# A change to a kernel

A Trainium2 kernel in raw Bass. Each change is traced through the code before it is run; then its result is given, and at the end why.

## The inputs

From the reference program:

~~~python
D_MODEL = 1024
BATCH = 1
SEQ = 1024
DEPTH = 1
N_MEM = 256
D_MIX = D_MODEL
RET_WIDTH = D_MIX // 2
RET_HEADS = 4
RET_HEAD_DIM = RET_WIDTH // RET_HEADS
POOL_WIDTH = D_MIX - RET_WIDTH
POOL_WINDOWS = (2, 4, 8, 16)
POOL_GROUP = POOL_WIDTH // len(POOL_WINDOWS)
IN_COLS = 4 * RET_WIDTH + POOL_WIDTH
CHUNK = 128
ROPE_BASE = 10000.0
XA_HEADS = 4
XA_HEAD_DIM = D_MODEL // XA_HEADS
D_FF = ((8 * D_MODEL // 3 + 255) // 256) * 256
CONV_WIDTH = 3
EPS = 1e-6
DEPTH_2 = 2
N_A_LAYERS = DEPTH_2 // 2
N_B_LAYERS = DEPTH_2 - N_A_LAYERS
HEAD_DIM = 128
GDN_HEADS = D_MODEL // HEAD_DIM
GDN_DK = HEAD_DIM
GDN_DV = HEAD_DIM
GDN_WIDTH = GDN_HEADS * HEAD_DIM
CONV_K = 4
CHUNK_2 = 64
FOX_HEADS = D_MODEL // HEAD_DIM
FOX_WIDTH = FOX_HEADS * HEAD_DIM
Q_BLOCK = 128
_drawn_inputs = setup_inputs
def setup_inputs(seed=0):
    out = dict(first_inputs(seed))
    for name, value in second_inputs(seed + 1).items():
        if name != "x":
            out[name + "_2"] = value
    return out
def setup_inputs(seed=0):
    import zlib
    import numpy as np
    out = dict(_drawn_inputs(seed))
    spreads = {}
    factors = {'ret_gn_g': 5.262,
     'xa_norm_g': 8.0,
     'mem_norm_g': 8.0,
     'ffn_norm_g': 3.037,
     'ffn_conv_b': 6.038,
     'kv_k_norm_2': 3.038,
     'fox_q_norm_2': 4.098}
    for name, (base, spread) in spreads.items():
        noise = np.random.default_rng([zlib.crc32(name.encode()), seed]).standard_normal(out[name].shape)
        drawn = base * np.exp(spread * noise) if base else spread * noise
        out[name] = __import__('jax').numpy.asarray(drawn.astype(out[name].dtype))
    for name, factor in factors.items():
        out[name] = (out[name] * factor).astype(out[name].dtype)
    return out
~~~

## The kernel

This version passes the check below. Parts that the changes do not touch are left out, as marked.

~~~python
import math
from contextlib import ExitStack
import numpy as np
import concourse.bass as bass
from concourse import mybir
F32 = mybir.dt.float32
F32R = mybir.dt.float32r
I32 = mybir.dt.int32
ALU = mybir.AluOpType
ACT = mybir.ActivationFunctionType
AX_X = mybir.AxisListType.X
P = 128
S = 1024
D = 1024
KT = D // P
HALF = 512
NB = S // P
EPS = 1e-6
N_MEM = 256
RET_HEADS, RET_DH = 4, 128
XA_HEADS, XA_DH = 4, 256
# ... lines 22 to 26 left out
GDN_HEADS, GDN_DK = 8, 128
FOX_HEADS, FOX_D = 8, 128
# ... lines 29 to 32 left out
T_RET = 0
# ... lines 34 to 41 left out
T_GDN = T_FF + 2 * PAIRS + 2 * FF_STEPS
T_GO = T_GDN + 4 * GDN_HEADS
T_FOX = T_GO + KT
T_FO = T_FOX + 4 * FOX_HEADS
FO_A = 3
# ... lines 47 to 57 left out
    at = {slab: i for i, slab in enumerate(order + [(m, KT - 1) for m in FINAL])}
# ... lines 59 to 69 left out
FO_TURN, FO_SLABS, FO_GROUPS = half_plan(FO_A)
FO_TILES = (len(FO_SLABS) + KT - 1) // KT
T_END = T_FO + FO_TILES
# ... lines 73 to 77 left out
EV_FOX = EV_GO + KT
EV_FO = EV_FOX + 4 * FOX_HEADS
# ... lines 80 to 92 left out
VEC_COLS = _n
# ... lines 94 to 108 left out
def shape_constants():
    i = np.arange(P)
    row, col = i[:, None], i[None, :]
# ... lines 112 to 122 left out
def build(nc, w_stream, x_t, mem_t, positions, vecs, rows, small_w, pool_w, consts, x_spill, c_rows, out):
    ctx = ExitStack()
    with ctx:
        def sb(name, shape, dt=F32):
            return ctx.enter_context(nc.sbuf_tensor(name, shape, dt))
        def sem(name):
            return ctx.enter_context(nc.semaphore(name))
        raw = [sb(f"w_raw{i}", [P, KT, P]) for i in range(2)]
        whi = [sb(f"w_hi{i}", [P, KT, P], F32R) for i in range(2)]
        wlo = [sb(f"w_lo{i}", [P, KT, P], F32R) for i in range(2)]
        const = sb("const", [P, CONST_COLS])
        vec = sb("vec", [P, VEC_COLS])
# ... lines 135 to 138 left out
        tiny = sb("tiny", [P, 16, 64])
        stat = sb("stat", [P, 32])
# ... lines 141 to 145 left out
        eps, unit_col = sb("eps", [P, 1]), sb("unit_col", [P, 1])
        both_g = sb("both_g", [P, KT])
        sum_w = sb("sum_w", [P, KT, 2])
        hhi = sb("h_hi", [P, KT, S], F32R)
        hlo = sb("h_lo", [P, KT, S], F32R)
# ... lines 151 to 159 left out
        H = sb("head", [P, 4, S])
        N = sb("norm", [P, 4, S])
        with nc.sbuf_tensor("yt", [P, KT, S], F32) as yt:
# ... lines 163 to 190 left out
        B_T, B_W = pool_flat[:, 0:SQ], pool_flat[:, SQ:2 * SQ]
# ... lines 192 to 208 left out
        POOL_U, POOL_B = [X[:, 5 * S + i * W_POOL:5 * S + (i + 1) * W_POOL] for i in range(2)]
        POOL_C, POOLED = Nf[:, 0:W_POOL], Nf[:, W_POOL:W_POOL + S]
        FP = S + 2
        gp = [ctx.enter_context(nc.psum_tensor(f"gemm{i}", [P, S], F32)) for i in range(2)]
        ps = [ctx.enter_context(nc.psum_tensor(f"small{i}", [P, S], F32)) for i in range(2)]
        pa, pb = ps[0][:, :], ps[1][:, :]
# ... lines 215 to 221 left out
        def ck(ap, n):
            return ap[:, n * P:(n + 1) * P]
        def over(ap, n):
            return ap.rearrange("p (a c) -> p a c", a=1).broadcast_to([P, n, P])
        ident, ones, triu = cn("ident"), cn("ones"), cn("triu")
        w_loaded = [sem(f"w_loaded{i}") for i in range(2)]
        vec_loaded, const_loaded = sem("vec_loaded"), sem("const_loaded")
# ... lines 229 to 231 left out
        w_gained, w_hi_done, w_split = sem("w_gained"), sem("w_hi_done"), sem("w_split")
        small_step, small_split = sem("small_step"), sem("small_split")
        eps_set = sem("eps_set")
        pe_slot = sem("pe_slot")
        tile_out, tile_added = sem("tile_out"), sem("tile_added")
        sq_ready, sq_added = sem("sq_ready"), sem("sq_added")
# ... lines 238 to 269 left out
        gd_kdec, v_turned, gd_vb = sem("gd_kdec"), sem("v_turned"), sem("gd_vb")
# ... lines 271 to 273 left out
        ch_ks, ch_r, ch_vn_mm, ch_vn, ch_s_mm, ch_s = (sem("ch_ks"), sem("ch_r"), sem("ch_vn_mm"), sem("ch_vn"),
# ... lines 275 to 277 left out
        share_mm, share_added = sem("share_mm"), sem("share_added")
# ... lines 279 to 283 left out
        RET, GDN, FOX = RET_HEADS, GDN_HEADS, FOX_HEADS
        NMIX, NMEM, NXA, NFF, NFIN, NGDN, NGP, NFOX, NFP = range(9)
# ... lines 286 to 288 left out
        HMIX, HRET, HMEM, HXA, HXO, HFF, HGDN, HGO, HFOX, HFO = range(10)
        Y_GDN, Y_FOX = RET, RET + GDN
        PLANES_ZERO = 32
        F_MM, F_OUT, F_E, F_READY = 2, 2, 2, 1
        C_MM, C_MOVED = 2, 16
# ... lines 294 to 300 stand in the diff
        POOL_AT = (36, 46, 60)
        SUM_PE = 4
# ... lines 303 to 309 stand in the diff
            late = 1 if w == XA_HEADS else 0
            return 1, 10 + late, 13 + late
        def xo_groups(s):
            for (a, first), (b, last) in zip(XO_STEPS, XO_STEPS[1:]):
                if a <= s <= b:
                    return first + (last - first) * (s - a) // (b - a)
# ... lines 316 to 327 left out
            return chain_at(w) + 3 * NB if w else 45
        def beside(w, s):
            return s + RISE.get(w, 0) % 3
# ... lines 331 to 337 stand in the diff
                    if (c == 1 and k == KT - 2 if f is None else k == KT - 1)]
        def rows_of(flat, h):
            return flat.rearrange("(h n) t -> h (n t)", n=NB)[h:h + 1].broadcast_to([P, S])
        def store_rows(engine, flat, src):
            return engine.dma_start(flat.rearrange("(h n) t -> n h t", n=NB), src)
# ... lines 343 to 348 stand in the diff
        def squares(j, k):
            if j == NMIX:
# ... lines 351 to 360 left out
        GDN_TILE = (1, 0, 2, 3)
# ... lines 362 to 365 left out
        def _(sp):
            sp.dma_start(raw[0][:, :, :], w_stream[0]).then_inc(w_loaded[0], 16)
            for k in range(KT):
                if k == 1:
                    sp.dma_start(raw[1][:, :, :], w_stream[1]).then_inc(w_loaded[1], 16)
                sp.dma_start(xres[:, k, :], x_t[k]).then_inc(x_loaded[k], 16)
            def load_pair(i):
                for t in range(2):
                    sp.wait_ge(w_split, 2 * i + t - 1)
                    sp.dma_start(raw[t][:, :, :], w_stream[2 * i + t]).then_inc(w_loaded[t], 16)
# ... lines 376 to 379 left out
            for n in range(T_FOX - T_GDN):
                t, src = T_GDN + n, T_GDN + n
                if t < T_GO:
                    src = T_GDN + n // 4 * 4 + GDN_TILE[n % 4]
                sp.wait_ge(w_split, t - 1)
                sp.dma_start(raw[t % 2][:, :, :], w_stream[src]).then_inc(w_loaded[t % 2], 16)
# ... lines 386 to 405 left out
                if n == 5 or (n % 4 == 2 and 0 < h < GDN):
# ... lines 407 to 412 left out
                    if h:
                        sp.wait_ge(ch_vn_mm, NB * h)
# ... lines 415 to 423 left out
            for n, runs in enumerate(FO_PIECES):
                t = T_FO + n
                sp.wait_ge(w_split, t - 1)
                for e, i, width in runs:
                    sp.dma_start(raw[t % 2][:, e:e + width, :],
                                 w_stream[T_FO + i // KT][:, i % KT:i % KT + width, :]).then_inc(w_loaded[t % 2], 16)
            for k in range(KT):
                sp.wait_ge(tile_added, 3 * KT + k + 1)
                sp.dma_start(out[k][:, half(0)], xres[:, k, half(0)]).then_inc(stored, 16)
        @block.gpsimd
# ... lines 434 to 440 stand in the diff
                nc.gpsimd.tensor_tensor(whi[d][:, :, :], raw[s][:, :, :], unit, ALU.mult).then_inc(w_hi_done, 1)
            def split_slot(t, s, turn, into=None, behind=False):
                d = s if into is None else into
                hi_slot(t, s, turn, d)
                pool.wait_ge(w_hi_done, t + 1)
                if behind:
                    pool.wait_ge(w_split, t)
                nc.gpsimd.tensor_tensor(wlo[d][:, :, :], raw[s][:, :, :], whi[d][:, :, :].bitcast(F32),
# ... lines 449 to 455 stand in the diff
                pool.dma_start(dst, src).then_inc(const_loaded, 16)
            pool.wait_ge(vec_loaded, 16)
            pool.wait_ge(const_loaded, 64)
            fcols = small_raw[:, :, N_AB:N_SMALL]
            gain = vec[:, VEC_AT["kv_g"]:VEC_AT["kv_g"] + KT].rearrange("p (k a) -> p k a", a=1)
            nc.gpsimd.tensor_tensor(fcols, fcols, gain.broadcast_to([P, KT, FOX]), ALU.mult).then_inc(small_step, 1)
            pool.wait_ge(small_step, 1)
            for c, width in ((0, N_AB), (N_AB, FOX)):
                nc.gpsimd.tensor_copy(small_hl[:, :, 2 * c:2 * c + width], small_raw[:, :, c:c + width]).then_inc(small_step, 1)
            pool.wait_ge(small_step, 3)
            for c, width in ((0, N_AB), (N_AB, FOX)):
                nc.gpsimd.tensor_tensor(small_hl[:, :, 2 * c + width:2 * (c + width)], small_raw[:, :, c:c + width],
                                        small_hl[:, :, 2 * c:2 * c + width].bitcast(F32), ALU.subtract).then_inc(small_split, 1)
            def split_pair(i):
                for s in range(2):
                    pool.wait_ge(pe_slot, 2 * i + s - 1)
                    split_slot(2 * i + s, s, i + 1)
# ... lines 473 to 495 left out
            pool.wait_ge(xa_probs, 2 * XA_HEADS - 1)
# ... lines 497 to 511 left out
            def fox_gain(i, j):
                t, s, name = T_FOX + j, j % 2, ("kv_g", "fox_g", "kv_g", "fox_g")[j]
                gain = vec[:, VEC_AT[name]:VEC_AT[name] + KT].rearrange("p (k a) -> p k a", a=1)
                pool.wait_ge(w_loaded[s], 32 * i + 16 * (t // 2 + 1))
                nc.gpsimd.tensor_tensor(raw[s][:, :, :], raw[s][:, :, :], gain.broadcast_to([P, KT, P]),
                                        ALU.mult).then_inc(w_gained, 1)
            def fox_split(i, j):
# ... lines 519 to 521 left out
                nc.gpsimd.tensor_tensor(whi[s][:, :, :], raw[s][:, :, :], unit, ALU.mult).then_inc(w_hi_done, 1)
                pool.wait_ge(w_hi_done, 4 * i + (t + 1))
                nc.gpsimd.tensor_tensor(wlo[s][:, :, :], raw[s][:, :, :], whi[s][:, :, :].bitcast(F32),
                                        ALU.subtract).then_inc(w_split, 1)
# ... lines 526 to 530 left out
            for k in range(KT):
                pool.wait_ge(h_hi_done, KT * HFOX + k + 1)
                nc.gpsimd.tensor_tensor(hlo[:, k, :], xres[:, k, :], hhi[:, k, :].bitcast(F32), ALU.subtract).then_inc(h_lo_done, 1)
# ... lines 534 to 548 left out
        def _(pe):
            mm = nc.tensor.matmul
            def dot3(dst, w_hi, w_lo, a_hi, a_lo, first, last):
                mm(dst, w_hi, a_hi, start=first, stop=False)
                mm(dst, w_hi, a_lo, start=False, stop=False)
                return mm(dst, w_lo, a_hi, start=False, stop=last)
            def gemm_tile(t, b, a_hi, a_lo, width, fresh=None, among=None, s0=0, held=None, frees=False):
                d = b if held is None else held
                pe.wait_ge(w_split, t + 1)
                for k in range(KT):
                    if fresh is not None:
                        pe.wait_ge(h_lo_done, KT * fresh + k + 1)
                    for c in range(0, width, HALF):
                        w = min(HALF, width)
                        last = dot3(gp[b][:, c:c + w], whi[d][:, k, :], wlo[d][:, k, :],
                                    a_hi[:, k, c:c + w], a_lo[:, k, c:c + w], k == 0, k == KT - 1)
                        if k == KT - 1 and c + w == width:
                            last.then_inc(pe_slot, 1)
                        elif frees and c + w == width:
# ... lines 568 to 576 stand in the diff
                        if b and second is not None:
                            pe.wait_ge(*second)
                    for c in range(2):
                        at = slice(c * HALF, (c + 1) * HALF)
                        d = held[b]
                        last = dot3(gp[b][:, at], whi[d][:, k, :], wlo[d][:, k, :], a_hi[:, k, at], a_lo[:, k, at],
                                    k == 0, k == KT - 1)
                        if k == KT - 1 and c:
                            last.then_inc(pe_slot, 1)
                        if among is not None:
                            among(n)
                        n += 1
            def early_group(t0, prod, i, n_k, out):
                m, k, c = i // (2 * n_k), i % (2 * n_k) // 2, i % 2 * HALF
                if k == c == 0:
                    pe.wait_ge(w_split, t0 + m + 1)
# ... lines 593 to 603 left out
            def part_groups(t0, prod, order, ev, lo, hi):
                for i in range(lo, hi):
                    slab, c = i // 2, i % 2 * HALF
                    (m, k), b = order[slab], slab // KT % 2
                    if c == 0:
                        if slab % KT == 0:
                            pe.wait_ge(w_split, t0 + slab // KT + 1)
# ... lines 611 to 617 left out
                    if c and k == KT - 2 and m < PART:
                        last.then_inc(share_mm, 1)
            def last_shares(t0, prod, ev, n):
                pe.wait_ge(w_split, t0 + KT)
                pe.wait_ge(h_lo_done, KT * (prod + 1))
                for f, m in enumerate(FINAL):
# ... lines 624 to 630 left out
                    last.then_inc(pe_slot if f == KT - 1 else share_mm, 1)
            def half_groups(lo, hi):
                for i in range(lo, hi):
# ... lines 634 to 636 left out
                    first = k == 0 or (f is not None and m < FO_A)
                    done = (k == KT - 2) if f is None else (k == KT - 1)
                    if fresh_tile:
                        pe.wait_ge(w_split, T_FO + slab // KT + 1)
                    if f is None:
                        b = m % 2
                        if first and c == 0:
                            pe.wait_ge(tile_out, EV_FO + m - 1)
                    else:
                        b = (FO_A + f) % 2
                        if first and f < 2:
                            pe.wait_ge(tile_out, EV_FO + FO_A + f - 1)
                        if c and first and f < 2:
                            pe.wait_ge(sq_added, SQ_FP + KT - 2)
                        elif first and f >= 2 and FO_TURN[f - 2] < FO_A:
                            pe.wait_ge(share_added, FO_ADDED + FO_A * c + FO_TURN[f - 2] + 1)
                        elif first and f >= 2:
                            pe.wait_ge(tile_out, EV_FO + FO_A + (KT - FO_A) * c + FO_TURN[f - 2] - FO_A + 1)
                    pe.wait_ge(h_lo_done, KT * HFO + (k + 1 if k < KT - 1 else KT + c))
                    head = mm(gp[b][:, at], whi[d][:, e, :], hhi[:, k, at], start=first, stop=False)
                    if fresh_tile and slab:
                        head.then_inc(pe_slot, 1)
                    mm(gp[b][:, at], whi[d][:, e, :], hlo[:, k, at], start=False, stop=False)
                    last = mm(gp[b][:, at], wlo[d][:, e, :], hhi[:, k, at], start=False, stop=done)
                    if i == len(FO_GROUPS) - 1:
                        last.then_inc(pe_slot, 1)
                    elif done and (f is not None or c == 1):
# ... lines 664 to 672 stand in the diff
                for n in range(4 * c, 4 * c + 4):
                    last = nc.tensor.transpose(ck(pa, n), R_TMP[:, n:n + 1].broadcast_to([P, P]), ident)
                last.then_inc(norm_wide, 1)
            def token_sums(dst, src):
                for n in range(NB):
                    last = mm(dst[:, n:n + 1], ck(src, n), ones[:, 0:1], start=True, stop=True)
# ... lines 679 to 683 left out
            def norm_sum(j, width=S):
                pe.wait_ge(sq_added, KT * (j + 1))
                src = N[:, 2, :] if j != NMEM else H[:, 1, 0:N_MEM]
# ... lines 687 to 736 left out
            def ret_among(w):
                def at(s):
                    if w == 0 and s == 36:
                        pe.wait_ge(const_loaded, 64)
                        pe.wait_ge(sq_added, KT * (NMIX + 1))
# ... lines 742 to 749 left out
                    if w == RET and s in POOL_AT:
                        pool_product(POOL_AT.index(s))
                return at
# ... lines 753 to 759 stand in the diff
                    gemm_tile(t, t % 2, hhi, hlo, S, None, among, 16 * j, W_LAUNCH if t == 2 else None, t == T_WOUT - 1)
            def pool_last(s):
                if s == 19:
                    pool_product(3)
            pe.wait_ge(tile_out, T_WOUT - 1)
            for i, (kind, m) in enumerate(MIX_OUT):
# ... lines 766 to 772 left out
                if i == 0:
                    gemm_pair(T_WOUT, hhi, hlo, HRET, pool_last, MIX_HELD[0:2], (tile_out, T_WOUT))
                elif i == 1:
# ... lines 776 to 811 left out
            def xa_among(w):
                def at(s):
                    if w == 0 and s == 14:
                        pe.wait_ge(sq_added, KT * (NXA + 1))
# ... lines 816 to 832 left out
            for w in range(XA_HEADS + 1):
                among = xa_among(w)
# ... lines 835 to 1070 left out
            for w in range(GDN + 1):
                among = gdn_among(w)
# ... lines 1073 to 1180 left out
            for w in range(FOX + 1):
                among = fox_among(w)
                if w == 0:
                    pe.wait_ge(tile_out, EV_FOX)
                    gemm_pair(T_FOX, hhi, hlo, HFOX, among)
                if w < FOX:
                    for j in range(0 if w else 2, 4):
                        t = T_FOX + 4 * w + j
                        pe.wait_ge(tile_out, EV_FOX + 4 * w + j - 1)
                        gemm_tile(t, t % 2, hhi, hlo, S, None, among, 16 * j, frees=t == T_FO - 1)
                else:
# ... lines 1192 to 1201 stand in the diff
            half_spread(1)
        @block.scalar
        def _(act):
# ... lines 1205 to 1211 left out
            def square(j, k, src):
                n = KT * j + k
                if n >= 2:
                    act.wait_ge(sq_added, n - 1)
                A(squares(j, k), src, ACT.Square).then_inc(sq_ready, 1)
            def root(j, width=S):
                act.wait_ge(norm_mm, j + 1)
                dst = N[:, 3, :] if j != NMEM else H[:, 1, N_MEM:2 * N_MEM]
                A(dst, pa[:, 0:width], ACT.Sqrt, bias=eps[:, 0:1], scale=1.0 / D).then_inc(norm_root, 1)
# ... lines 1221 to 1227 left out
            def evac(t, ev, dst, b, func=ACT.Copy, width=S):
                act.wait_ge(pe_slot, t + 1)
                A(dst, gp[b][:, 0:width], func).then_inc(tile_out, 1)
            def part_out(order, lo, hi, n):
                for m in parts_done(order, lo, hi):
                    act.wait_ge(share_mm, (PART + KT - 1) * n + m + 1)
                    A(yt[:, m, :], gp[m % 2][:, :], ACT.Copy).then_inc(tile_out, 1)
            def shares_out(ev, n, norm):
                for f, m in enumerate(FINAL):
                    if f < 2:
                        act.wait_ge(share_mm, (PART + KT - 1) * n + PART + f + 1)
                        A(yt[:, m, :], gp[m % 2][:, :], ACT.Copy).then_inc(tile_out, 1)
# ... lines 1240 to 1243 left out
            def half_square(m, c, f):
                n = SQ_FP + KT * c + f
                act.wait_ge(sq_added, n - 1)
                A(half_squares(c, f), yt[:, m, half(c)], ACT.Square).then_inc(sq_ready, 1)
            def half_out(lo, hi):
                for m, c, f in fo_units(lo, hi):
                    if f is None:
                        act.wait_ge(share_mm, FO_MM + m + 1)
                        A(yt[:, m, :], gp[m % 2][:, :], ACT.Copy).then_inc(tile_out, 1)
                        continue
                    if m < FO_A:
                        act.wait_ge(share_added, FO_ADDED + FO_A * c + m + 1)
# ... lines 1256 to 1263 stand in the diff
            def half_root(c):
                act.wait_ge(norm_mm, NFP + 1 + c)
                A(R_TMP[:, 4 * c:4 * c + 4], pa[:, c * HALF:c * HALF + 4], ACT.Sqrt, bias=eps[:, 0:1],
# ... lines 1267 to 1277 stand in the diff
            act.wait_ge(h_lo_done, KT * (HMIX + 1))
            act.wait_ge(sq_added, KT * (NMIX + 1))
            def ret_tile(h, j):
                t = T_RET + 4 * h + j
                if j < 2:
# ... lines 1283 to 1288 left out
                    A(dst, gp[t % 2][:, :], ACT.Copy)
                    A(SWAPPED[j][0:64, :], gp[t % 2][64:P, :], ACT.Copy)
                    A(SWAPPED[j][64:P, :], gp[t % 2][0:64, :], ACT.Copy).then_inc(tile_out, 1)
                elif j == 2:
# ... lines 1293 to 1312 left out
            for w in range(RET + 1):
                g, h = w - 1, w
                for s in range(65):
                    if h < RET and s in (16, 32, 48, 64):
                        ret_tile(h, s // 16 - 1)
                    if w == 0 and s == 36:
                        act.wait_ge(norm_mm, NMIX + 1)
                        A(R_H, pa[:, 0:NB], ACT.Sqrt, bias=eps[:, 0:1], scale=1.0 / D).then_inc(norm_root, 1)
# ... lines 1321 to 1681 left out
            for w in range(FOX + 1):
                g, h = w - 1, w
                for s in range(65):
                    if w == FOX - 1 and s in range(51, 64, 2):
                        hi_y((s - 51) // 2)
                    if w == 0 and s == 33:
# ... lines 1688 to 1691 left out
                        A(tiny[:, 0:2, :].rearrange("p a (n c) -> p n a c", n=NB),
                          pb[:, 0:2 * NB * FOX].rearrange("p (n a c) -> p n a c", n=NB, a=2), ACT.Copy).then_inc(gates_out, 1)
# ... lines 1694 to 1730 left out
                    if h < FOX and s == 49:
                        act.wait_ge(fx_rstd, 2 * h + 1)
                        A(R_QK, R_QK, ACT.Sqrt, bias=eps[:, 0:1], scale=1.0 / FOX_D).then_inc(fx_root, 1)
                    if h < FOX and s == 62:
# ... lines 1735 to 1745 left out
                                n = min(q + 1 - 4 * r, 4) * P
                                A(X4(5)[:, r * HALF:r * HALF + n], pb[:, 0:n], ACT.Copy).then_inc(fx_pt, 1)
                    if w == FOX:
# ... lines 1749 to 1757 stand in the diff
            half_out(fo_groups(64), len(FO_GROUPS))
            half_root(1)
            for k in range(KT):
# ... lines 1761 to 1764 left out
                act.dma_start(out[k][:, half(1)], xres[:, k, half(1)]).then_inc(stored, 16)
            act.wait_ge(stored, 2 * 16 * KT)
        @block.vector
        def _(dve):
# ... lines 1769 to 1775 left out
            def add_square(j, k, by=1):
                n = KT * j + k
                wide = j != NMEM
                ssq = H[:, 0, :] if j == NXA else N[:, 2, :] if wide else H[:, 1, 0:N_MEM]
                src = squares(j, k)
                dve.wait_ge(sq_ready, n + 1)
                if k == 0:
                    if j:
                        dve.wait_ge(norm_mm, j)
                    V.tensor_copy(ssq, src).then_inc(sq_added, 1)
                else:
                    dve.wait_ge(sq_added, n)
                    V.tensor_tensor(ssq, ssq, src, ALU.add).then_inc(sq_added, by)
# ... lines 1789 to 1793 left out
            def lo_part(p, k, src, dst_hi, dst_lo):
                dve.wait_ge(h_hi_done, KT * p + k + 1)
                V.tensor_tensor(dst_lo[:, k, :], src, dst_hi[:, k, :].bitcast(F32), ALU.subtract).then_inc(h_lo_done, 1)
            def norm_to_h(j, p, c, src, gain, dst_hi, dst_lo):
# ... lines 1798 to 1802 left out
                for k in range(KT):
                    if k >= 2:
                        dve.wait_ge(h_lo_done, KT * p + k - 1)
                    if gain is None:
                        V.tensor_tensor(t(k), src(k), r, ALU.mult).then_inc(norm_scaled, 1)
                    else:
                        V.scalar_tensor_tensor(t(k), src(k), vc(gain, k), r, ALU.mult, ALU.mult).then_inc(norm_scaled, 1)
# ... lines 1810 to 1901 left out
            def pool(j, win):
                W = W_POOL
                dve.wait_ge(tile_out, T_RET + 4 * RET + j + 1)
                src, dst, step = POOL_U, POOL_B, 1
                while step < win:
                    done(V.tensor_tensor(dst[:, PAD:], src[:, PAD:], src[:, PAD - step:W - step], ALU.add))
                    settle()
                    src, dst = dst, (POOL_C if dst is POOL_B else POOL_B)
# ... lines 1910 to 2218 left out
            def block_inverses(h):
# ... lines 2220 to 2240 left out
                for b in (4, 8):
                    n, cube, shape = BLK // (2 * b), b * b * b, [N_BLK, b, b, b]
                    part = B_W[:, 0:n * b * b].rearrange("p (a i j) -> p a i j", i=b, j=b)
# ... lines 2244 to 2275 left out
            def gdn_front(h, s):
# ... lines 2277 to 2284 left out
                if s == (beside(h, 27) if h else 38):
                    dve.wait_ge(rows_in, 16 * (h + 1))
                    for n in range(NB):
                        col = n * GDN + h
# ... lines 2289 to 2319 left out
            def gdn_back(g, w, s):
# ... lines 2321 to 2324 left out
                for l, b in enumerate(LEVELS):
                    at = level_at(w) + LEVEL_SLOTS * l
                    if s == at:
                        dve.wait_ge(inv_x_mm, NL * g + l + 1)
                        if l == NL - 1:
                            V.tensor_copy(XB[64:P, :], pa[64:P, 0:HALF]).then_inc(inv_x, 1)
                            continue
# ... lines 2332 to 2339 left out
                                        ALU.add).then_inc(inv_t, 1)
                if s == values_at(w):
                    dve.wait_ge(v_turned, g + 1)
# ... lines 2343 to 2348 stand in the diff
                at = chain_at(w)
# ... lines 2350 to 2365 stand in the diff
                            V.tensor_copy(state[:, :], pa[:, P:2 * P]).then_inc(ch_s, 1)
                        else:
                            dve.wait_ge(ch_s, u)
                            V.scalar_tensor_tensor(state[:, :], state[:, :], tiny[:, 8, col:col + 1], pa[:, P:2 * P], ALU.mult,
# ... lines 2370 to 2416 left out
            def add_shares(t0, ev, n, norm):
                for f, m in enumerate(FINAL):
                    if f >= 2:
                        if f < KT - 1:
                            dve.wait_ge(share_mm, (PART + KT - 1) * n + PART + f + 1)
# ... lines 2422 to 2452 left out
            def fox_gates():
# ... lines 2454 to 2464 left out
                V.scalar_tensor_tensor(tiny[:, 3, :], tiny[:, 2, :], -1.0, tiny[:, 2, :], ALU.mult, ALU.max).then_inc(gates_e, 1)
                dve.wait_ge(gates_e, F_E + 2)
                V.scalar_tensor_tensor(tiny[:, 11, :], tiny[:, 2, :], 0.0, tiny[:, 3, :], ALU.min, ALU.subtract).then_inc(gates_ready, 1)
# ... lines 2468 to 2480 left out
            def fox_max(g, q):
# ... lines 2482 to 2493 left out
                done(V.tensor_reduce(stat[:, 12 + z:13 + z], sc[:, 0:last + P], AX_X, ALU.max))
                settle()
                V.tensor_scalar(stat[:, 14 + z:15 + z], stat[:, 12 + z:13 + z], -1.0, None, ALU.mult).then_inc(fx_s, 1)
            def fox_rescale(g, q):
                z = 4 * (q % 2)
                dve.wait_ge(fx_exp, NB * g + q + 1)
                if q == 3:
                    V.reciprocal(stat[:, 15 + z:16 + z], stat[:, 15 + z:16 + z]).then_inc(fx_recip, 1)
                    return
                done(V.reciprocal(stat[:, 15 + z:16 + z], stat[:, 15 + z:16 + z]))
                settle()
                p = X4(3 + q % 2)[:, 0:(q + 1) * P]
                V.tensor_scalar(p, p, stat[:, 15 + z:16 + z], None, ALU.mult).then_inc(fx_p, 1)
            def fox_gate(g, f):
                cols = slice(f * HALF, (f + 1) * HALF)
# ... lines 2509 to 2515 stand in the diff
                    dve.wait_ge(norm_mm, NFP)
# ... lines 2517 to 2523 stand in the diff
                        continue
                    if m < FO_A:
                        dve.wait_ge(share_mm, FO_MM + FO_A + KT * c + f + 1)
# ... lines 2527 to 2533 stand in the diff
                V.reciprocal(R_TMP[:, 4 * c:4 * c + 4], R_TMP[:, 4 * c:4 * c + 4]).then_inc(norm_rstd, 1)
            def half_lo(c):
                dve.wait_ge(h_hi_done, KT * HFO + KT + c)
                V.tensor_tensor(hlo[:, KT - 1, half(c)], yt[:, KT - 1, half(c)], hhi[:, KT - 1, half(c)].bitcast(F32),
                                ALU.subtract).then_inc(h_lo_done, 1)
# ... lines 2539 to 2544 stand in the diff
                                       ALU.mult, ALU.mult).then_inc(post_scaled, 1)
            def half_x(c, k):
                dve.wait_ge(post_scaled, KT * (1 + c) + k + 1)
                V.tensor_tensor(xres[:, k, half(c)], xres[:, k, half(c)], pb[:, half(k % 2)], ALU.add).then_inc(tile_added, 1)
# ... lines 2549 to 2555 stand in the diff
                        fox_gates()
                    if w == 0 and s == 49:
                        fox_sums()
                    if h < FOX and s == 64:
# ... lines 2560 to 2564 left out
                        V.tensor_tensor(H[:, 2 + h % 2, :], gp[t % 2][:, :], WIDE_FOX, ALU.mult).then_inc(tile_out, 1)
# ... lines 2566 to 2572 left out
                    if h == FOX:
                        half_adds(fo_groups(s - 1), fo_groups(s))
                        if s in (24, 47):
# ... lines 2576 to 2586 stand in the diff
                            dve.wait_ge(fx_sq, 2 * h + j + 1)
                            if h:
                                dve.wait_ge(fx_wide, h)
# ... lines 2590 to 2608 left out
                    if s == 55:
                        k = H[:, h % 2, :]
                        dve.wait_ge(fx_wide, h + 1)
                        V.scalar_tensor_tensor(k, k, stat[:, 24:25], pa, ALU.mult, ALU.mult).then_inc(fx_qk, 1)
                    if s == 60:
                        fox_max(h, 0)
# ... lines 2615 to 2621 stand in the diff
                if k >= OUT_POOL:
                    half_x(1, k)
def kernel(**inputs):
# ... lines 2625 to 2629 left out
    def by_head(w, order):
        blocks = w.reshape(KT, P, KT, P)
        slabs = np.stack([blocks[k, :, m] for m, k in order + [(m, KT - 1) for m in FINAL]], 1)
# ... lines 2633 to 2652 left out
    vecs = {"mix_g": a["mix_norm_g"], "mem_g": a["mem_norm_g"], "xa_g": a["xa_norm_g"], "ffn_g": a["ffn_norm_g"],
# ... lines 2654 to 2681 left out
~~~

## The check

Each version is built for the chip and then run in the instruction-level simulator with its race detector on. The run must end, and the outputs must be finite and agree with the reference within bounds. A version can fail by a data race, a semaphore race, a deadlock, NaN or inf, wrong values, a read of memory that it has not written, or a refusal by the build. The simulator fills memory that was never written with NaN and refuses most reads of bytes that still belong to an earlier tile.

## Change 1, to the kernel above

~~~diff
--- before.py
+++ after.py
@@ -294,7 +294,7 @@
         MIX_HELD = [0, W_MIXED] + [i % 3 for i in range(2, len(MIX_OUT))]
         XO_EARLY = 2 * 2 * (KT - 2)
         XO_HIGH = [(XA_HEADS - 1, 21), (XA_HEADS - 1, 23), (XA_HEADS - 1, 25), (XA_HEADS - 1, 27), (XA_HEADS, 0), (XA_HEADS, 1)]
-        XO_LOW = XO_HIGH[0:4] + [(XA_HEADS, 5), (XA_HEADS, 6)]
+        XO_LOW = XO_HIGH[0:4] + [(XA_HEADS, 2), (XA_HEADS, 3)]
         XO_STEPS = ((0, 2), (1, 2), (11, 9), (14, 11), (17, 12), (27, 19), (30, 20), (31, XO_EARLY))
         N_GROUPS = 2 * KT * (KT - 1)
         OUT_POOL = 5
@@ -303,7 +303,7 @@
         SUM_GP = 2
         SQ_FIN, SQ_FOX, SQ_FP = KT * NFIN, KT * NFOX, KT * (NFP + 1)
         ACC = {0: H[:, 2, :], 1: H[:, 3, :]}
-        FO_FROM, FO_TO = 4, 67
+        FO_STEPS = ((0, 4), (26, 49), (50, 91), (67, len(FO_GROUPS)))
         GO_FROM, GO_TO = 1, 62
         RET_LAG = {1: 10}
         def xa_at(w):
@@ -331,7 +331,10 @@
         def key_turn_at(w):
             return chain_at(w) + 15 if w else 36
         def fo_groups(s):
-            return len(FO_GROUPS) * min(max(s - FO_FROM, 0), FO_TO - FO_FROM) // (FO_TO - FO_FROM)
+            for (a, first), (b, last) in zip(FO_STEPS, FO_STEPS[1:]):
+                if a <= s <= b:
+                    return first + (last - first) * (s - a) // (b - a)
+            return 0
         FO_MM, FO_ADDED = PART + KT - 1, PART
         def fo_units(lo, hi):
             return [(m, c, f) for _, m, k, c, f in FO_GROUPS[lo:hi]
@@ -343,6 +346,8 @@
         def half(c):
             return slice(c * HALF, (c + 1) * HALF)
         def half_squares(c, f):
+            if (c, f) == (1, KT - 1):
+                return N[:, 1, half(1)]
             return gp[f % 2][:, half(1 - c)] if c or f < KT - 2 else N[:, f % 2, half(c)]
         def parts_done(order, lo, hi):
             return [m for m in range(PART) if lo <= 2 * order.index((m, KT - 2)) + 1 < hi]
@@ -434,7 +439,6 @@
         def _(pool):
             nc.gpsimd.memset(unit_col[:, :], 1.0).then_inc(eps_set, 1)
             nc.gpsimd.memset(eps[:, :], EPS).then_inc(eps_set, 1)
-            pool.dma_start(vec[:, :], vecs).then_inc(vec_loaded, 16)
             unit = unit_col[:, 0:1].rearrange("p (a b) -> p a b", a=1).broadcast_to([P, KT, P])
             def hi_slot(t, s, turn, d):
                 pool.wait_ge(w_loaded[s], 16 * turn)
@@ -449,7 +453,9 @@
                                         ALU.subtract).then_inc(w_split, 1)
             pool.wait_ge(eps_set, 2)
             split_slot(0, 0, 1)
-            split_slot(1, 1, 1)
+            pool.wait_ge(w_hi_done, 2)
+            nc.gpsimd.tensor_tensor(wlo[1][:, :, :], raw[1][:, :, :], whi[1][:, :, :].bitcast(F32),
+                                    ALU.subtract).then_inc(w_split, 1)
             pool.dma_start(H[:, 3, :].bitcast(I32), positions.broadcast_to([P, S])).then_inc(pos_loaded, 16)
             for dst, src in ((const[:, :], consts), (row[:, :], rows.broadcast_to([P, N_SMALL])),
                              (small_raw[:, :, :], small_w), (poolw[:, :, :], pool_w)):
@@ -568,9 +574,10 @@
                             last.then_inc(h_free, 1)
                         if among is not None:
                             among(s0 + 2 * k + c // HALF)
-            def gemm_pair(t, a_hi, a_lo, fresh, among=None, held=(0, 1), second=None):
+            def gemm_pair(t, a_hi, a_lo, fresh, among=None, held=(0, 1), second=None, lead=1):
                 n = 0
-                for k, b in [(k, b) for k in range(KT - 2) for b in range(2)] + [(k, b) for b in range(2) for k in (KT - 2, KT - 1)]:
+                order = [(k, b) for b in range(2) for k in range(lead)] + [(k, b) for k in range(lead, KT - 2) for b in range(2)]
+                for k, b in order + [(k, b) for b in range(2) for k in (KT - 2, KT - 1)]:
                     pe.wait_ge(h_lo_done, KT * fresh + k + 1)
                     if k == 0:
                         pe.wait_ge(w_split, t + b + 1)
@@ -664,9 +671,14 @@
                         last.then_inc(share_mm, 1)
             def half_sums(c):
                 pe.wait_ge(sq_added, SQ_FP + KT * (c + 1))
-                for n in range(4 * c, 4 * c + 4):
-                    at = c * HALF + n % 4
-                    last = mm(pa[:, at:at + 1], ck(N[:, 2, :], n), ones[:, 0:1], start=True, stop=True)
+                parts = (N[:, 2, :], N[:, 1, :])[0:1 + c]
+                for i, part in enumerate(parts):
+                    if i:
+                        pe.wait_ge(sq_ready, SQ_FP + 2 * KT)
+                    for n in range(4 * c, 4 * c + 4):
+                        at = c * HALF + n % 4
+                        last = mm(pa[:, at:at + 1], ck(part, n), ones[:, 0:1], start=(i == 0 and n == 4 * c),
+                                  stop=(i == c and n == 4 * c + 3))
                 last.then_inc(norm_mm, 1)
             def half_spread(c):
                 pe.wait_ge(norm_rstd, S_FP + 1 + c)
@@ -753,7 +765,7 @@
             for w in range(RET + 1):
                 among = ret_among(w)
                 if w == 0:
-                    gemm_pair(T_RET, hhi, hlo, HMIX, among)
+                    gemm_pair(T_RET, hhi, hlo, HMIX, among, lead=2)
                 for j in range(0 if w else 2, 4):
                     t = T_RET + 4 * w + j
                     pe.wait_ge(tile_out, t - 1)
@@ -1192,10 +1204,10 @@
                     for s in range(64):
                         among(s)
                         half_groups(fo_groups(s - 1), fo_groups(s))
-                        if s == 48:
+                        if s == 51:
                             pe.wait_ge(fx_s, NB * FOX)
                             half_sums(0)
-                        if s == 51:
+                        if s == 54:
                             half_spread(0)
             half_groups(fo_groups(63), len(FO_GROUPS))
             half_sums(1)
@@ -1256,8 +1268,9 @@
                     else:
                         if (c, f) == (1, KT - 1):
                             act.wait_ge(pe_slot, T_END)
-                        else:
-                            act.wait_ge(share_mm, FO_MM + FO_A + KT * c + f + 1)
+                            A(half_squares(c, f), gp[(FO_A + f) % 2][:, half(c)], ACT.Square).then_inc(sq_ready, 1)
+                            continue
+                        act.wait_ge(share_mm, FO_MM + FO_A + KT * c + f + 1)
                         A(yt[:, m, half(c)], gp[(FO_A + f) % 2][:, half(c)], ACT.Copy).then_inc(tile_out, 1)
                         act.wait_ge(tile_out, EV_FO + FO_A + (KT - FO_A) * c + m - FO_A + 1)
                     half_square(m, c, f)
@@ -1267,11 +1280,17 @@
                   scale=1.0 / D).then_inc(norm_root, 1)
             def nt(k):
                 return N[:, k % 2, :]
+            act.dma_start(vec[:, :], vecs).then_inc(vec_loaded, 16)
             act.wait_ge(eps_set, 2)
+            A(stat[:, 28:29], eps[:, 0:1], ACT.Copy)
             act.wait_ge(vec_loaded, 16)
             for k in range(KT):
                 act.wait_ge(x_loaded[k], 16)
                 A(hhi[:, k, :], xres[:, k, :], ACT.Copy, scale=vc("mix_g", k)).then_inc(h_hi_done, 1)
+                if k == 1:
+                    act.wait_ge(w_loaded[1], 16)
+                    act.wait_ge(w_hi_done, 1)
+                    A(whi[1][:, :, :], raw[1][:, :, :], ACT.Copy).then_inc(w_hi_done, 1)
             for k in range(KT):
                 square(NMIX, k, xres[:, k, :])
             act.wait_ge(const_loaded, 64)
@@ -1749,9 +1768,9 @@
                         half_out(fo_groups(s - 1), fo_groups(s))
                         if s in (24, 47):
                             hi_half(s // 47)
-                        if s == 48:
+                        if s == 51:
                             half_root(0)
-                        if s == 49:
+                        if s == 52:
                             act.wait_ge(spilled, 2 * 16 * KT)
                             for k in range(KT):
                                 act.dma_start(xres[:, k, :], x_spill[k]).then_inc(x_loaded[k], 16)
@@ -2343,6 +2362,10 @@
                     dve.wait_ge(gd_kdec, g + 1)
                     V.tensor_tensor(chunks(N[:, 3, :]), chunks(pb), by_token(chunks(pb), by_head[:, g % 2, K_NORM, :]),
                                     ALU.mult).then_inc(gd_vb, 1)
+                    dve.wait_ge(gd_vb, g + 1)
+                    if g:
+                        dve.wait_ge(ch_vn_mm, NB * g)
+                    V.tensor_copy(rhs_r[:, :], ck(N[:, 3, :], 0)).then_inc(ch_r, 1)
                 if s == level_at(w) + (6 if w in (1, 2) else 4):
                     dve.wait_ge(gd_growth, g + 1)
                     V.tensor_tensor(N[:, 1, :], N[:, 1, :], yt[:, g, :], ALU.mult).then_inc(gd_qg, 1)
@@ -2350,16 +2373,11 @@
                 if s >= at and (s - at) // 3 < NB:
                     n = (s - at) // 3
                     u, col = NB * g + n, n * GDN + g
-                    if (s - at) % 3 == 0:
-                        if u:
-                            dve.wait_ge(ch_vn_mm, u)
-                        if n == 0:
-                            dve.wait_ge(gd_vb, g + 1)
-                            V.tensor_copy(rhs_r[:, :], ck(N[:, 3, :], 0)).then_inc(ch_r, 1)
-                        else:
-                            dve.wait_ge(ch_ks, (NB - 1) * g + n)
-                            V.scalar_tensor_tensor(rhs_r[:, :], pa[:, 0:P], tiny[:, 10, col:col + 1], ck(N[:, 3, :], n), ALU.mult,
-                                                   ALU.add).then_inc(ch_r, 1)
+                    if (s - at) % 3 == 0 and n:
+                        dve.wait_ge(ch_vn_mm, u)
+                        dve.wait_ge(ch_ks, (NB - 1) * g + n)
+                        V.scalar_tensor_tensor(rhs_r[:, :], pa[:, 0:P], tiny[:, 10, col:col + 1], ck(N[:, 3, :], n), ALU.mult,
+                                               ALU.add).then_inc(ch_r, 1)
                     if (s - at) % 3 == 2:
                         dve.wait_ge(ch_s_mm, u + 1)
                         if n == 0:
@@ -2509,7 +2527,7 @@
                 dve.wait_ge(fx_o, NB * g + 4 * f + 4)
                 dve.wait_ge(z_gate, Y_FOX + g + 1)
                 V.tensor_tensor(yt[:, g, cols], pb[:, HALF:S], H[:, 2 + g % 2, cols], ALU.mult).then_inc(fx_y, 1)
-            def half_add_square(c, f):
+            def half_add_square(c, f, by=1):
                 n, ssq, src = SQ_FP + KT * c + f, N[:, 2, half(c)], half_squares(c, f)
                 dve.wait_ge(sq_ready, n + 1)
                 if f == 0:
@@ -2517,7 +2535,7 @@
                     V.tensor_copy(ssq, src).then_inc(sq_added, 1)
                 else:
                     dve.wait_ge(sq_added, n)
-                    V.tensor_tensor(ssq, ssq, src, ALU.add).then_inc(sq_added, 1)
+                    V.tensor_tensor(ssq, ssq, src, ALU.add).then_inc(sq_added, by)
             def half_adds(lo, hi):
                 for m, c, f in fo_units(lo, hi):
                     if f is None:
@@ -2527,7 +2545,11 @@
                         dve.wait_ge(tile_out, EV_FO + m + 1)
                         V.tensor_tensor(yt[:, m, half(c)], yt[:, m, half(c)], gp[(FO_A + f) % 2][:, half(c)],
                                         ALU.add).then_inc(share_added, 1)
-                    if f:
+                    if (c, f) == (1, KT - 1):
+                        half_add_square(c, f - 1, 2)
+                        dve.wait_ge(sq_ready, SQ_FP + 2 * KT)
+                        V.tensor_copy(yt[:, m, half(c)], gp[(FO_A + f) % 2][:, half(c)]).then_inc(tile_out, 1)
+                    elif f:
                         half_add_square(c, f - 1)
             def half_rstd(c):
                 dve.wait_ge(norm_root, NFP + 1 + c)
@@ -2539,6 +2561,8 @@
             def half_scale(c, k):
                 if k == 0:
                     dve.wait_ge(norm_wide, W_FP + 1 + c)
+                    if c:
+                        dve.wait_ge(tile_out, EV_FO + FO_A + 2 * (KT - FO_A))
                 dve.wait_ge(x_loaded[k], 64)
                 dst = yt[:, k, half(c)] if c and k < OUT_POOL else pb[:, half(k % 2)]
                 V.scalar_tensor_tensor(dst, yt[:, k, half(c)], vc("fox_post_g", k), pa[:, half(c)],
@@ -2549,7 +2573,7 @@
             for w in range(FOX + 1):
                 g, h = w - 1, w
                 for s in range(65):
-                    for k, at in enumerate(((FOX - 1, 54), (FOX - 1, 56), (FOX - 1, 57), (FOX, 3), (FOX, 5), (FOX, 6), (FOX, 7))):
+                    for k, at in enumerate(((FOX - 1, 54), (FOX - 1, 56), (FOX - 1, 57), (FOX, 1), (FOX, 3), (FOX, 5), (FOX, 7))):
                         if (w, s) == at:
                             lo_part(HFO, k, yt[:, k, :], hhi, hlo)
                     if w == 0 and s == 41:
@@ -2576,11 +2600,11 @@
                             half_lo(s // 47)
                         if s == 47:
                             half_add_square(0, KT - 1)
-                        if s == 48:
+                        if s == 51:
                             half_rstd(0)
-                        if 52 <= s < 52 + KT:
-                            half_scale(0, s - 52)
-                            half_x(0, s - 52)
+                        if 55 <= s < 55 + KT:
+                            half_scale(0, s - 55)
+                            half_x(0, s - 55)
                         continue
                     for j in range(2):
                         if s == 4 * j + (43 if h else 45):
@@ -2615,7 +2639,6 @@
                     if s == 62:
                         fox_rescale(h, 0)
             half_adds(fo_groups(64), len(FO_GROUPS))
-            half_add_square(1, KT - 1)
             half_rstd(1)
             for k in range(KT):
                 half_scale(1, k)
~~~

### Trace

1. Hunks in order.
 - `XO_LOW`: DVE lo parts k=4,5 move to (4,2),(4,3).
 - `FO_STEPS` replaces the linear `fo_groups`. It touches gp, share_mm and tile_out timing.
 - `half_squares(1,7)` becomes N[:,1,half(1)].
 - The vec DMA moves from Pool to ACT. whi[1] of tile 1 is written by ACT (w_hi_done), wlo[1] still by Pool.
 - `gemm_pair` gains `lead`; the first pair uses 2.
 - `half_sums` sums two parts into pa with shared start flags. half_sums/spread/root/rstd/scale(0) and the xres reload move three steps later.
 - ACT squares the last unit straight from gp; DVE copies it to yt and raises tile_out. The f=6 add increments by 2.
 - A stat[:,28] copy is added.
 - The GDN rhs_r copy for chunk 0 moves to `values_at`.
 - `half_scale(1,0)` waits on tile_out. HFO lo parts 3..5 move to (8,1),(8,3),(8,5).

2. `XO_LOW`. The hi parts are at (4,0),(4,1) and lo parts at (4,2),(4,3). `lo_part` waits `h_hi_done, KT*p+k+1`, so the lo part follows its hi part whatever the step. Closed.

3. `FO_STEPS` counts. Groups: 3 partial tiles × 7 k × 2 halves = 42, then per half 3 shares + 5×8 = 43, so 128 in all. New values: s=0 gives 4, s=6 gives 4+270//26=14, s=23 gives 43, s=24 gives 45, s=26 gives 49, s=47 gives 49+882//24=85, s=50 gives 91. The integer formulas agree at the joints, and s=-1 gives 0. `half_add_square(0,7)` at s=47 needs half 0 finished: 85 groups, just met, and `half_adds` at 47 runs before it.

4. Can the k=7 part deadlock? `half_lo(0)` is at s=24, after `half_adds`. At s=23 the range (42,43) is taken. If group 42 were a one-group share, DVE would wait at s=23 on share_mm for a matmul needing `half_lo(0)`. The body of `half_plan` is left out. The old schedule decides it: old fo_groups(46)=85 and fo_groups(47)=87, so DVE took groups 85 and 86 before `half_lo(1)` at s=47. With a share first, that kernel would hang, yet it passed. `FO_TURN` is one order for both halves, so f=0 is a full tile. Its k=7 group is then index 49, taken at s=27, and in half 1 index 92, taken after s=50. No wait on an unissued lo part follows.

5. Earlier groups at the start. In the densest order (m-major) k sits at indices 2k, 2k+1. k=3 is taken at s=2 (lo at 1), k=4 at s=3 (lo at the top of 3), k=5 by s=5 (lo at 5). k=6 (index 12) is taken at s=6 while its lo part is at the top of s=7. PE then stalls after `among(6)`, and ACT stalls in `half_out` at s=6, which stands at the step's end. DVE must still reach step 7 using PE and ACT work of steps up to 6, issued before those stalls. `half_adds` passes over f None with `continue`. No cycle shows in the printed lines; the fox tail's own waits are partly left out.

6. gp slots. m=0 waits `tile_out, EV_FO + m - 1` and m=1 waits EV_FO, so group 0 at s=0 still waits for the fox evacuations. hlo/hhi reuse for HFO rests on h_free behind h_hi_done, independent of the steps.

7. Startup. Pool raises w_hi_done to 1. ACT waits `w_loaded[1], 16` and `w_hi_done, 1`, writes whi[1] and raises it to 2. Pool waits 2 before reading whi[1] and raw[1]; the DMA is ordered through ACT. Tile 2's hi makes 3, as `t + 1` expects. The next raw[1] load waits w_split 2, after Pool's read, which follows ACT's. No cycle: Pool's first part needs only w_loaded[0] and eps_set; SP issues both loads unconditionally. vec has its own semaphore and both readers wait 16. The stat[:,28] copy reads eps after `eps_set, 2`; later uses of that column are not printed, though ACT's later increments follow it.

8. `lead`. lead=1 yields (0,0),(0,1),(1,0),..., the old order. lead=2 yields (0,0),(1,0),(0,1),(1,1),(2,0)...; still 32 groups, k=0 first in each bank, so start and w_split waits stand. h_lo_done 2 is waited before tile 1; ACT produces hhi k=1 before its whi[1] copy, and that copy does not need PE.

9. `half_sums`. For c=0 the start is on n=0 only, in pa bank 0. The Trainium skill's PSUM page says first_mm clears the bank's bits and later matmuls overwrite where clear, so columns 1..3 are overwritten. For c=1, bank 1: n=4 clears, 5..7 overwrite, then part two adds to all four. Nothing else starts a group there in between. Sum correct.

10. Last unit counts. The (1,6) square raises sq_ready to SQ_FP+15. DVE adds it with `by=2`: waits sq_added SQ_FP+14, reaches +16, which PE awaits. ACT's direct square makes sq_ready +16, awaited by PE before part two and by DVE before its copy. The missing `half_add_square(1,7)` is replaced by part two, so nothing is dropped or doubled.

11. Banks there. (3+7)%2=0, so ACT reads gp[0] half 1; DVE concurrently reads square (1,6) in gp[0] half 0, the other bank. DVE reads half 1 only after sq_ready +16. PE is finished by pe_slot T_END. N[:,1,half(1)] is apart from the half 0 squares; the fox tail's users of N are left out, but the write comes after all matmuls.

12. tile_out total: 3 + 5 + 5 = 13. ACT has waited for its 12th before the last square, and DVE makes the 13th. `half_scale(1,0)` waits EV_FO+3+10, so yt[:,7,half(1)] has landed. PE has no tile_out wait that DVE's increment could satisfy early.

13. Steps moved by three: PE, ACT and DVE agree on 51; spread is 54, scale is 55..62, inside range(65). x_loaded 64 comes from the ACT reload at s=52, before DVE's 55. ACT's half_out before it depends on adds at earlier DVE steps.

14. GDN. At `values_at`, DVE waits gd_vb g+1, then `ch_vn_mm, NB*g`, the same count as the old u at n=0. The previous head's chain ended in its own window, so no later DVE step is needed. ch_r still rises once per chunk in order, and n≥1 keeps both waits. Whether rhs_r serves anything between the two places is not printed.

15. Weighing. The nearest thing to a fault is the faster group schedule against `half_lo(0)` at s=24; the order implied by the old schedule closes it. The riskiest new access is the ACT square and DVE copy of the last gp half, closed by `dve.wait_ge(sq_ready, SQ_FP + 2 * KT)`. The residue is in unprinted fox and rhs_r lines. The forecast is that the version passes.

Verdict before the run: it passes the check (chance of passing: 80 in 100).

### Result

The version passed the check. It also gave the right result on a Trainium2 chip.

## Why change 1 passed

A near version failed with a data race:

~~~text
PsumBankConflict: PSUM bank conflict (core 0): Activation READ(gemm0) and the earlier DVE READ(gemm0) both use PSUM bank 1, partitions 0-31, and nothing orders them: the earlier instruction is DVE instruction #1954 and engine Activation is only synchronized with DVE instructions through #1945.
Prior Instruction I-19677 : DVE TensorCopy wait:S[pe_slot]>=212 out=[dt.float32@yt_set+7680:[[8192, 128], [1, 512]]] in=[dt.float32@gemm0_set+512:[[1024, 128], [1, 512]]]  update:S[tile_out]++1
[cut]
~~~

From that version to this one:

~~~diff
--- before.py
+++ after.py
@@ -2548,5 +2548,5 @@
                     if (c, f) == (1, KT - 1):
                         half_add_square(c, f - 1, 2)
-                        dve.wait_ge(pe_slot, T_END)
+                        dve.wait_ge(sq_ready, SQ_FP + 2 * KT)
                         V.tensor_copy(yt[:, m, half(c)], gp[(FO_A + f) % 2][:, half(c)]).then_inc(tile_out, 1)
                     elif f:
~~~

The place most exposed is the last unit, (c, f) = (1, KT - 1). ACT now squares `gp[(FO_A + f) % 2][:, half(c)]` directly, and DVE copies those same columns to `yt`. With FO_A = 3 and f = 7 that is gemm0, columns 512 to 1023, bank 1. ACT waits only `act.wait_ge(pe_slot, T_END)`.

In the near version DVE also waited only for `pe_slot`, so PE released both readers together. The message names this pair: an Activation READ of gemm0 and a DVE TensorCopy with `wait:S[pe_slot]>=212`, input offset +512, output `yt` +7680 = 7 × 1024 + 512.

This version's `dve.wait_ge(sq_ready, SQ_FP + 2 * KT)` is met only by the increment on ACT's square. It orders the reads and, through ACT's own wait, still follows PE.

The rule is in the message and in the Trainium skill's PSUM page: two engines must not touch one bank × quadrant at once, reads against reads included. The page measures error 1004 and wrong data on trn2; the near version on a chip is not run. Before the change ACT alone read these columns, copying them to `yt` before squaring.

DVE's preceding add reads bank 0 of gemm0, so it may overlap ACT's read. `half_scale(1, 0)` waits for the thirteenth `tile_out` of this stage before using the copy.

The trace in hindsight. The forecast was right. Step 11 decided it: same gemm0 bank, with DVE held until `sq_ready` reaches +16; step 15 named that line. One phrase is false: step 7 says that both readers of `vec` wait for 16, but DVE reads it too, through `vc(...)` in `norm_to_h` and `half_scale`, and what orders DVE behind the load is not in a printed wait on `vec_loaded`. The other steps hold as far as the printed lines show. Recounted: 42 + 2 × 43 = 128 groups; the new `fo_groups` gives 43, 45 and 85 at s = 23, 24 and 47; `tile_out` gains 3 + 5 + 5 = 13; `sq_added` goes from 14 to 16.

Steps 4 and 5 rested on the unprinted `half_plan`, step 4 inferring the order from the old kernel passing and step 5 assuming an m-major one. Steps 6, 7, 11 and 14 left users of hhi/hlo, `stat`, `N` and `rhs_r` to omitted lines. The pass settles that no deadlock or race was found there in this build, and the chip run gave the right result.

To carry over. When a change lets a second engine read a PSUM region that another engine also reads, check that one read waits for an increment that shows the other complete; a shared wait on the matmul does not order two readers of one bank × quadrant.
